# A change to a kernel

A Trainium2 kernel in Tile. Each change is traced through the code before it is run; then its result is given, and at the end why.

## The inputs

From the reference program:

~~~python
D_MODEL = 1024
BATCH = 1
SEQ = 512
DEPTH = 2
CTX_LEN = 256
GRID_W = 64
D_FF = 2816
N_MOD = 9
EPS = 1e-6
ROPE_BASE = 10000.0
Q_BLOCK = 128
MLA_HEADS = 8
MLA_NOPE = 64
MLA_ROPE = 32
MLA_V = 64
MLA_Q_LORA = 384
MLA_KV_LORA = 256
CONV_CH = 512
CONV_WIDTH = 31
HEAD_DIM = 64
GQA_HEADS = 8
GQA_KV_HEADS = 2
NA_HEADS = 8
WIN_H = 8
WIN_W = 16
EVEN_KV_COLS = MLA_KV_LORA + MLA_ROPE
EVEN_CONV_OFF = EVEN_KV_COLS + MLA_Q_LORA
EVEN_COLS = EVEN_CONV_OFF + 2 * CONV_CH
GQA_KV_W = GQA_KV_HEADS * HEAD_DIM
GQA_Q_W = GQA_HEADS * HEAD_DIM
NA_W = NA_HEADS * HEAD_DIM
ODD_KV_COLS = 2 * GQA_KV_W + 2 * NA_W
ODD_COLS = ODD_KV_COLS + GQA_Q_W + NA_W
MIX_OUT = MLA_HEADS * MLA_V + CONV_CH
kernel_name = "hybrid_conv_mla_gqa_natten_dit_block"
_drawn_inputs = setup_inputs
def setup_inputs(seed: int = 0) -> dict:
    key = jax.random.key(seed)
    k_x, k_c, k_ctx, k_cc, k_layers = jax.random.split(key, 5)
    inputs = {
        "x": jax.random.normal(k_x, (BATCH, SEQ, D_MODEL), jnp.float32),
        "c": jax.random.normal(k_c, (BATCH, D_MODEL), jnp.float32),
        "ctx": jax.random.normal(k_ctx, (BATCH, CTX_LEN, D_MODEL), jnp.float32),
        "c_ctx": jax.random.normal(k_cc, (D_MODEL,), jnp.float32),
    }
    layer_keys = jax.random.split(k_layers, DEPTH)
    for i in range(DEPTH):
        inputs.update(_layer_params(layer_keys[i], i))
    return inputs
def setup_inputs(seed=0):
    import zlib
    import numpy as np
    out = dict(_drawn_inputs(seed))
    spreads = {}
    factors = {'ctx': 3.265,
     'l0_mod_b': 3.49,
     'l0_ffn1_norm': 8.0,
     'l0_mix_norm': 8.0,
     'l0_mla_q_norm': 8.0,
     'l0_mla_w_uq': 3.418,
     'l0_mla_kv_norm': 8.0,
     'l0_mla_q_gain': 8.0,
     'l0_mla_k_gain': 8.0,
     'l0_conv_glu_b': 29.136,
     'l0_conv_dw_b': 30.141,
     'l0_conv_ln_g': 41.557,
     'l0_conv_ln_b': 38.529,
     'l0_ffn2_norm': 8.0,
     'l1_mod_b': 4.047,
     'l1_ffn1_norm': 8.0,
     'l1_mix_norm': 8.0,
     'l1_gqa_q_gain': 26.163,
     'l1_gqa_k_gain': 8.0,
     'l1_na_q_gain': 8.0,
     'l1_na_k_gain': 8.0,
     'l1_na_rpb': 57.869,
     'l1_ffn2_norm': 31.92}
    for name, (base, spread) in spreads.items():
        noise = np.random.default_rng([zlib.crc32(name.encode()), seed]).standard_normal(out[name].shape)
        drawn = base * np.exp(spread * noise) if base else spread * noise
        out[name] = __import__('jax').numpy.asarray(drawn.astype(out[name].dtype))
    for name, factor in factors.items():
        out[name] = (out[name] * factor).astype(out[name].dtype)
    return out
~~~

## The kernel

This version passes the check below. Parts that the changes do not touch are left out, as marked.

~~~python
from contextlib import ExitStack
import numpy as np
import concourse.bass as bass
import concourse.tile as tile
from concourse import mybir
F32 = mybir.dt.float32
F32R = mybir.dt.float32r
AF = mybir.ActivationFunctionType
ALU = mybir.AluOpType
AX = mybir.AxisListType
D = 1024
DFF = 2816
NF = DFF // 128
NL = 512
NC = 256
NT = NL + NC
# ... lines 17 to 21 left out
CW = NL + NC + 15
C1 = NL + 15
MLA_SCALE = 96.0 ** -0.5
HD_SCALE = 64.0 ** -0.5
NEG = -1.0e30
LNREG = ((0, 512, 0), (512, 768, C1))
# ... lines 28 to 35 left out
QNP = (0, 0, 0)
Q3 = 0
QN_E = lambda nc: nc.vector
# ... lines 39 to 45 left out
QTV = True
ROPE_E = lambda nc, i: nc.vector
DT = (0, 0, 0, 0, 0, 0, 99, 0)
PT = (0, 0, 0, 0, 0, 0, 99, 0)
TAPT = (0, 2, 4, 5)
PTAPT = (0, 2, 4)
LR, LT, LV = 2, 4, 7
ORD = "SLXTRHMUVB"
HD = 0
NLATE = 3
# ... lines 56 to 61 stand in the diff
BA = 1
SPLIT = (0, 1, 2, 4)
QUART = (2, 4, 6, 7)
QUART6 = (2, 4, 5, 6)
_COLS = {}
def _cols():
    if _COLS:
        return _COLS
    off = 0
    for name, n in (
        ("modb0", 72), ("modb1", 72), ("nrm0", 24), ("nrm1", 24), ("sel", 8), ("sel4", 4),
        ("kvg", 2), ("qg", 3), ("gq96", 1), ("gk96", 1), ("glub", 8), ("dw", 124), ("dwb", 4),
        ("lng", 4), ("lnb", 4), ("gkr", 32), ("gqr", 32), ("cosm", 64), ("sinm", 64),
        ("gqq", 64), ("gqk", 64), ("naq", 64), ("nak", 64), ("cosh", 128), ("sinh", 128),
        ("ident", 128),
# ... lines 77 to 81 left out
class Kern:
    def __init__(self, tc, es, ins, out, dbg=None):
# ... lines 84 to 88 left out
        self.nc = tc.nc
        self.I = ins
        self.out = out
        self.dbg = dbg or {}
        self.uid = 0
        self.pdn = 0
        pool = lambda n, b, **k: es.enter_context(tc.tile_pool(name=n, bufs=b, **k))
        const = pool("const", 1)
        self.wr = pool("wr", 2)
        self.mr = pool("mr", 2)
# ... lines 99 to 106 stand in the diff
        nc = self.nc
        cols = _cols()
        self.sT = const.tile([128, 8, 32], F32, name="sT")
        nc.sync.dma_start(self.sT, ins["cT"])
        nc.scalar.activation(self.sT, self.sT, AF.Silu)
        self.small = const.tile([128, cols["_n"][0]], F32, name="small")
        nc.scalar.dma_start(self.small, ins["small"])
        self.sl = pool("sl", 1)
        self.rb = const.tile([128, NT], F32, name="rb")
# ... lines 116 to 121 stand in the diff
        nc.vector.memset(self.ones, 1.0)
        self.epst = const.tile([128, 1], F32, name="epst")
        nc.vector.memset(self.epst, EPS)
        self.identr = const.tile([128, 128], F32R, name="identr")
        nc.vector.tensor_copy(self.identr, self.col("ident"))
        self.gcomb = const.tile([128, 1], F32, name="gcomb")
        self.nagq = const.tile([128, 64], F32, name="nagq")
        self.evflip = 0
    def col(self, name):
        o, n = _cols()[name]
        return self.small[:, o:o + n]
# ... lines 133 to 135 left out
    def area(self, tag):
        w = AREA_D if tag[0] == "D" else AREA
        return self.sl.tile([128, w], F32, name=self.nm(tag + "_"), tag=tag)
    def rows(self, tags, w, n=8, per=2):
        if isinstance(tags, str):
            tags = [tags + str(i) for i in range(4)]
        ts = [self.area(t) for t in tags[:(n + per - 1) // per]]
        return [ts[i // per][:, (i % per) * w:(i % per + 1) * w] for i in range(n)]
    def t768(self):
        return self.tmp.tile([128, CW + 1], F32, name=self.nm("t"), tag="t")[:, :NT]
    def mt(self):
        return self.mr.tile([128, 1024], F32, name=self.nm("m"), tag="m")
    def stat(self, n):
        if n <= 8:
            return self.sts.tile([128, 8], F32, name=self.nm("sm"), tag="sm")[:, :n]
        return self.st.tile([128, 96], F32, name=self.nm("st"), tag="st")[:, :n]
    def pda(self):
        return self.psa.tile([128, 1024], F32, name=self.nm("pa"), tag="pa")
    def pdb(self):
        return self.psb.tile([128, 1024], F32, name=self.nm("pb"), tag="pb")
    def pd(self):
        self.pdn += 1
        return self.pdb() if self.pdn % 3 == 0 else self.pda()
    def p1(self):
        return self.pss.tile([128, 512], F32, name=self.nm("p1"), tag="p1")
    def mm(self, out, l, r, st, sp):
        self.nc.tensor.matmul(out, l.bitcast(F32R), r.bitcast(F32R), start=st, stop=sp)
    def mmf(self, out, l, r, st, sp):
        self.nc.tensor.matmul(out, l, r, start=st, stop=sp)
    def tt(self, o, a, b, op, e=None):
        (e or self.nc.vector).tensor_tensor(o, a, b, op=op)
    def stt(self, o, a, s, b, op0, op1):
        self.nc.vector.scalar_tensor_tensor(o, a, s, b, op0=op0, op1=op1)
# ... lines 169 to 172 left out
    def unit(self, src, n, pin=lambda i: i, r=None):
        r = self.raw(src, n) if r is None else r
        hi = self.ws.tile([128, 1024], F32R, name=self.nm("wh"), tag="wh")[:, :n]
        lo = self.ws.tile([128, 1024], F32R, name=self.nm("wl"), tag="wl")[:, :n]
        pin(self.nc.scalar.copy(hi, r))
        pin(self.nc.vector.tensor_tensor(lo, r, hi.bitcast(F32), op=ALU.subtract))
        return hi, lo
    def pcopy(self, o, a, s=1.0):
        self.nc.gpsimd.tensor_scalar(o, a, s, 1.0, op0=ALU.mult, op1=ALU.mult)
    def evac(self, o, a):
        self.evflip ^= 1
        if self.evflip:
            self.nc.scalar.copy(o, a)
        else:
            self.nc.vector.tensor_copy(o, a)
    def split(self, hi, lo, src, he="act"):
        hr = hi.bitcast(F32R)
        if he == "act":
            self.nc.scalar.copy(hr, src)
# ... lines 192 to 195 left out
        self.tt(lo.bitcast(F32R), src, hi, ALU.subtract)
    def rstd(self, ss, n, inv_n, mul=None, pin=lambda i: i):
        nc = self.nc
        v = self.stat(n)
        s = self.stat(n)
        r = self.stat(n)
        t = self.stat(n)
        if isinstance(inv_n, float):
            inv_n = [(lambda a: a, inv_n)]
        for sl, iv in inv_n:
            pin(nc.vector.tensor_scalar(sl(v), sl(ss), iv, EPS, op0=ALU.mult, op1=ALU.add))
        pin(nc.scalar.activation(s, v, AF.Sqrt))
        pin(nc.vector.reciprocal(r, s))
        pin(nc.vector.scalar_tensor_tensor(t, r, -0.5, v, op0=ALU.mult, op1=ALU.mult))
        pin(nc.vector.tensor_tensor(t, t, r, op=ALU.mult))
        pin(nc.vector.scalar_tensor_tensor(r, t, 1.5, r, op0=ALU.add, op1=ALU.mult))
        if mul is not None:
            pin(nc.vector.tensor_scalar(r, r, mul, None, op0=ALU.mult))
        return r
    def rb_from_acc(self, inv_n, nt, t0=0):
        for f in self.rb_steps(inv_n, nt, lambda i: i, self.t768, t0):
            f()
    def rb_steps(self, inv_n, nt, pin, buf, t0=0):
# ... lines 219 to 237 left out
        st = [f0, f1]
# ... lines 239 to 270 left out
    def mod_dve(self):
# ... lines 272 to 296 left out
        st = {}
# ... lines 298 to 350 left out
    def prep(self, d, lat_only, pin=None):
        for a, b, v in self.segs(lat_only):
            s = self.am[:, d, v:v + 1]
            if pin:
                hi, x = self.xh[d][:, a:b], self.xv[d][:, a:b]
# ... lines 356 to 360 left out
    def prep_rows(self, lat_only):
        W = 514 if lat_only else 770
        self.xh = self.rows("B", W)
        self.xl = self.rows("C", W)
    def prep_shift(self, L, m, lat_only):
        W = 514 if lat_only else 770
# ... lines 367 to 373 left out
    def ffn(self, win, wout, lat_only, after, mid=None, late=None, fill=(), raws=(), split=None):
        nc = self.nc
        nt = NL if lat_only else NT
        W = nt + 2
# ... lines 378 to 389 left out
        self.slots = 2 * NF + 8 * len(CHUNKS) - 2
        if lat_only:
            v2 = lambda p: p.rearrange("p (b n) -> p b n", b=2)[:, :, :256]
            r2 = lambda p: p[:, :512].rearrange("p (b n) -> p b n", b=2)
        else:
            v2 = lambda p: p[:, :768]
            r2 = lambda p: p
        pt = {}
# ... lines 398 to 506 left out
    def sweep(self, src, off, N, kper, tiles, first=None):
        nd = (len(tiles) + 1) // 2
        pds = [self.pd() for _ in range(nd)]
        pt = [pds[i // 2][:, (i % 2) * 512:(i % 2) * 512 + N] for i in range(len(tiles))]
        kept = []
        def part(k, kn, w, ts_):
            wh, wl = w
            for kk in range(kn):
                ws = slice(kk * N, (kk + 1) * N)
                for t in ts_:
                    ts = slice(t * 128, (t + 1) * 128)
                    for j, (h, w) in enumerate(((self.hh, wh), (self.hl, wh), (self.hh, wl))):
                        self.mm(pt[t], h[k + kk][:, ts], w[:, ws], k + kk == 0 and j == 0, k + kk == 7 and j == 2)
        for k in range(0, 8, kper):
            kn = min(kper, 8 - k)
            kept.append((k, kn, self.unit(src[:, off + k * N:off + (k + kn) * N], kn * N)))
            part(*kept[-1], tiles[:first])
        if first is not None:
            for a in kept:
                part(*a, tiles[first:])
        return pt
    def up_tile(self, ps, hi, lo, t, ws, c0, N):
        n = len(ws)
        ts = slice(t * 128, (t + 1) * 128)
        for k in range(n):
            wh, wl = ws[k]
            for j, (h, w) in enumerate(((hi, wh), (lo, wh), (hi, wl))):
                self.mm(ps[:, :N], h[k][:, ts], w[:, c0:c0 + N], k == 0 and j == 0, k == n - 1 and j == 2)
    def pin(self, ins):
        self.tc.keep_in_program_order(ins)
    def flow(self, items, wo, pre):
        nc = self.nc
        pin = self.pin
        st = {}
# ... lines 541 to 543 left out
        N = len(items)
        for i in range(N + LV):
            for o in ORD:
                if o == "B" and i + BA < N or o == "S" and i == 0:
                    for b in range(0 if o == "S" else i + BA, i + BA + (o == "B")):
# ... lines 549 to 553 left out
                elif o == "T" and LT <= i < N + LT:
                    P, _, m = st[i - LT]
                    pt = self.pdb()
                    for k in range(m // 128):
                        ks = slice(k * 128, (k + 1) * 128)
                        pin(nc.tensor.transpose(pt[:, ks], P[:, ks], self.col("ident")))
                    PT = self.t768()
                    pin(nc.scalar.copy(PT[:, :m], pt[:, :m]))
                    st[i - LT] = PT
                elif o == "R" and LR <= i < N + LR:
                    P, sm, m = st[i - LR]
                    ri = self.stat(1)
                    pin(nc.vector.reciprocal(ri, sm))
                    pin(nc.gpsimd.tensor_scalar(P[:, :m], P[:, :m], ri, 1.0, op0=ALU.mult, op1=ALU.mult))
                elif o == "M" and i < N:
                    if bias[i] is not None:
                        pin(nc.vector.tensor_tensor(ps[:, 0:256], ps[:, 0:256], bias.pop(i), op=ALU.add))
                    nm = self.stat(1)
                    pin(nc.vector.tensor_reduce(nm, ps[:, :n], axis=AX.X, op=ALU.max, negate=True))
                    P = self.t768()
                    sm = self.stat(1)
                    pin(nc.scalar.activation(P[:, :n], ps[:, :n], AF.Exp, bias=nm, accum_out=sm))
                    st[i] = (P, sm, n)
                elif o == "V" and i >= LV:
                    put.append(items[i - LV][2](st.pop(i - LV)))
# ... lines 579 to 587 left out
                elif o == "U" and i in pre:
                    self.pre.append(self.unit(wo[len(self.pre)], 1024, pin))
                elif o == "X" and i < N:
# ... lines 591 to 594 left out
    def pair_values(self, PT, second, col, v0, v1):
        self.PTs.append(PT)
# ... lines 597 to 601 left out
        for kt in range(n):
            for i, v in enumerate((v0[kt], v1[kt])):
                self.pin(self.nc.tensor.matmul(self.po[i * 64:(i + 1) * 64, col:col + 128], v,
# ... lines 605 to 616 left out
        pv = po.rearrange("p (a n) -> p a n", a=n)
        self.pin(self.nc.vector.tensor_copy(ov[r, :, 0, :], pv[0:64]))
        self.pin(self.nc.vector.tensor_copy(ov[r, :, 1, :], pv[64:128]))
    def rope_tables(self, gname, cname, sname, n, h):
        T = self.t768()[:, :4 * n * h].rearrange("p (i t j) -> p i t j", i=4, t=n)
        g = self.col(gname)
        cs = self.col(cname).rearrange("p (t j) -> p t j", t=n)
        sn = self.col(sname).rearrange("p (t j) -> p t j", t=n)
        g1 = g[:, :h].unsqueeze(1).broadcast_to((128, n, h))
        g2 = g[:, h:2 * h].unsqueeze(1).broadcast_to((128, n, h))
# ... lines 627 to 636 stand in the diff
            for k in range(8):
                ks = slice(k * 128, (k + 1) * 128)
                for i, (w, x) in enumerate(((wh, self.hh), (wh, self.hl), (wl, self.hh))):
                    for a, b in ((0, 512), (512, 768)):
                        self.mm(p[:, a:b], w[:, ks], x[k][:, a:b], k == 0 and i == 0, k == 7 and i == 2)
        sg = self.t768()
        gb = self.col("glub")
        nc.scalar.activation(sg, pp[1][:, :768], AF.Sigmoid, bias=gb[:, 4 + c:5 + c])
        yl = self.yb[c][:, 15:527].rearrange("p (r w) -> p w r", r=8)
        self.stt(yl, pp[0][:, 0:512].rearrange("p (w r) -> p w r", r=8), gb[:, c:c + 1],
                 sg[:, 0:512].rearrange("p (w r) -> p w r", r=8), ALU.add, ALU.mult)
        self.stt(self.yb[c][:, 15 + C1:15 + C1 + NC], pp[0][:, 512:768], gb[:, c:c + 1], sg[:, 512:768], ALU.add, ALU.mult)
    def conv_taps(self, c, lo, hi, pool, pin=lambda i: i):
# ... lines 650 to 652 left out
        dw = self.col("dw")[:, c * 31:(c + 1) * 31]
        for w in range(lo, hi):
            yw = y[:, w:w + CW]
            if w == 0:
                pin(nc.scalar.activation(cv, yw, AF.Identity, bias=self.col("dwb")[:, c:c + 1], scale=dw[:, 0:1]))
            elif pool:
                t = self.ctmp or self.mt()[:, :CW]
                pin(nc.gpsimd.tensor_scalar(t, yw, dw[:, w:w + 1], 1.0, op0=ALU.mult, op1=ALU.mult))
                pin(nc.gpsimd.tensor_tensor(cv, cv, t, op=ALU.add))
            else:
                pin(nc.vector.scalar_tensor_tensor(cv, yw, dw[:, w:w + 1], cv, op0=ALU.mult, op1=ALU.add))
    def conv_ln(self):
# ... lines 665 to 667 left out
        def mean(a, b, o):
# ... lines 669 to 671 left out
            def f():
                for c in range(4):
                    y = cv[c][:, o:o + b - a]
                    pin(nc.vector.scalar_tensor_tensor(y, mu, -1.0 / 512, y, op0=ALU.mult, op1=ALU.add))
            return f
        def sq(c):
            t = self.acc if c == 0 else self.mt()
            for a, b, o in LNREG:
                pin(nc.scalar.activation(t[:, a:b], cv[c][:, o:o + b - a], AF.Square))
            if c:
                pin(nc.gpsimd.tensor_tensor(self.acc, self.acc, t[:, :NT], op=ALU.add))
        def scale(c):
# ... lines 684 to 686 left out
        rb = self.rb_steps(1.0 / 512, NT, pin, self.mt)
        mm = lambda i: (rb[i](), rb[i + 1])[1]
        st = [lambda r=r: mean(*r) for r in LNREG]
        st += [lambda c=c: sq(c) for c in range(4)]
        st += [lambda: mm(0), lambda: None, lambda: mm(2), lambda: mm(4)]
        st += [lambda c=c: scale(c) for c in range(4)]
        return st
    def conv_act(self):
        nc = self.nc
        ops = []
        for c0, th, tl in ((0, "E0", "E1"), (2, "D2", "D3")):
            ss = []
            for c in (c0, c0 + 1):
                z = self.cv[c]
                s = self.t768()
                g = self.col("lng")[:, c:c + 1]
                bb = self.col("lnb")[:, c:c + 1]
                nc.scalar.activation(s[:, 0:512].rearrange("p (w r) -> p r w", r=8),
                                     z[:, 0:512].rearrange("p (r w) -> p r w", r=8), AF.Silu, bias=bb, scale=g)
                nc.scalar.activation(s[:, 512:768], z[:, C1:C1 + 256], AF.Silu, bias=bb, scale=g)
                ss.append(s)
            hi = self.rows([th], NT, 2)
            lo = self.rows([tl], NT, 2)
            for i in range(2):
                self.split(hi[i], lo[i], ss[i], CONVHI)
                ops.append((hi[i], lo[i]))
        return ops
    def even_mixer(self):
        nc = self.nc
        self.yb = self.rows(["D0", "D1"], YW, 4)
# ... lines 717 to 729 stand in the diff
            nc.vector.tensor_copy(natA[t], pt[t][:, 0:256])
            nc.vector.tensor_copy(kr[:, t, :], pt[t][:, 256:288])
# ... lines 732 to 741 stand in the diff
        d3 = [(3, w) for w in range(TAPS3, 31)]
        def taps(i):
            for q, n in ((pq, PT[i]), (tq, DT[i])):
# ... lines 745 to 787 stand in the diff
            p = self.pd()
            self.up_tile(p, ckh, ckl, t, wk, 0, 512)
            self.up_tile(p[:, 512:1024], ckh, ckl, t, wk, 512, 512)
            (nc.scalar.copy if EVB[1] else nc.vector.tensor_copy)(K[t][:, :, 0:64], h8(p[:, 0:512]))
            nc.scalar.copy(V[t], p[:, 512:1024])
            sq = self.t768()
            nc.scalar.activation(sq[:, 0:512], p[:, 0:512], AF.Square)
            if i == 0:
                sK = self.stat(16)
            nc.vector.tensor_reduce(sK[:, i * 8:i * 8 + 8], h8(sq[:, 0:512]), axis=AX.X, op=ALU.add)
# ... lines 798 to 818 stand in the diff
            p = (self.p1() if pin == self.pin else self.pdb())[0:96, 0:384]
            nat, hi, lo = (K, kth, ktl) if j < 2 else (Q, qth, qtl)
            t0 = (j % 2) * 3
            cs = slice(t0 * 128, t0 * 128 + 384)
            hi, lo = hi[:, cs], lo[:, cs]
            for t in range(3):
                pin(nc.tensor.transpose(p[:, t * 128:(t + 1) * 128], nat[t0 + t][:, h, :], self.col("ident")))
            g = self.gcomb[0:96, :] if j < 2 else self.ones[0:96, 0:1]
            if HI_ACT:
                pin(nc.scalar.activation(hi.bitcast(F32R), p, AF.Copy, scale=g))
            else:
                pin(nc.vector.tensor_scalar(hi.bitcast(F32R), p, g, None, op0=ALU.mult))
            f = lambda: pin(nc.vector.scalar_tensor_tensor(lo.bitcast(F32R), p, g, hi, op0=ALU.mult, op1=ALU.subtract))
# ... lines 832 to 879 stand in the diff
                if 0 not in orow:
                    orow[0] = self.rows(["E2", "E3"], NT, 4)
                hi, lo = orow[0][j], orow[0][2 + j]
            else:
                hi, lo = self.rows([("D0", "D1")[j - 2]], NT, 2)
            pin(nc.scalar.copy(hi.bitcast(F32R), O[j]))
            pin(nc.vector.tensor_tensor(lo.bitcast(F32R), O[j], hi, op=ALU.subtract))
            return hi, lo
        orow = {}
        def mk(h, t):
            gs, n = (((0, 512, 0), (512, 768, 512)), 768) if t < 4 else (((512, 768, 0),), 256)
            kt0, nk = (0, 6) if t < 4 else (4, 2)
            def S():
                kth, ktl, qth, qtl = (b[0:96, :] for b in bufs[h % 3])
                ts = slice(t * 128, (t + 1) * 128)
                s = self.pda()
                for j, (q, k) in enumerate(((qth, kth), (qtl, kth), (qth, ktl))):
                    for a, b, o in gs:
                        self.pin(nc.tensor.matmul(s[:, o:o + b - a], q[:, ts].bitcast(F32R), k[:, a:b].bitcast(F32R),
                                                  start=j == 0, stop=j == 2))
                return s
            def V_(PT):
                vs = [V[kt0 + kt][:, h * 64:(h + 1) * 64] for kt in range(nk)]
                self.pair_values(PT, t % 2, (t // 2) * 128, vs, vs)
# ... lines 904 to 911 stand in the diff
            if t in PTAPT and p3:
                w3 = p3.pop(0)[1]
                ex.append(lambda: self.conv_taps(3, w3, w3 + 1, True, self.pin))
            if 1 <= t <= 4 and h < 7:
                ex.append(lambda: quarter(h + 1, t - 1))
            if h * 6 + t in OSP:
                ex.append(lambda: done.update({OSP.index(h * 6 + t): osplit(OSP.index(h * 6 + t), self.pin)}))
            if h * 6 + t >= LN0 and ln and not tq and not p3:
# ... lines 920 to 927 stand in the diff
        for f in ln:
            f = f()
            if f:
                f()
        ops = [osplit(j) if j not in done else done[j] for j in range(4)]
        return ops + self.conv_act()
    def rope_q(self, x, T, nh):
        tm = [self.t768()[:, 0:nh * 32].rearrange("p (h j) -> p h j", h=nh) for _ in range(4)]
        x1, x2 = x[:, :, 0:32], x[:, :, 32:64]
        e = (self.nc.vector, self.nc.gpsimd, self.nc.vector, self.nc.gpsimd)
        for i, y in enumerate((x1, x2, x1, x2)):
            self.tt(tm[i], y, T[i].unsqueeze(1).broadcast_to((128, nh, 32)), ALU.mult, e[i])
        self.tt(x1, tm[0], tm[1], ALU.subtract)
        self.tt(x2, tm[2], tm[3], ALU.add, self.nc.gpsimd)
    def head_stats(self, src, dst, sq, nh):
        self.nc.scalar.activation(sq[:, :nh * 64], src, AF.Square)
        self.nc.vector.tensor_reduce(dst, sq[:, :nh * 64].rearrange("p (h e) -> p h e", h=nh), axis=AX.X, op=ALU.add)
    def odd_mixer(self):
        nc = self.nc
        A0, A1, D2, D3, E2, E3 = (self.area(n) for n in ("A0", "A1", "D2", "D3", "E2", "E3"))
        h8 = lambda a: a.rearrange("p (h e) -> p h e", h=8)
        cq = [h8(A0[:, 512 * t:512 * (t + 1)]) for t in range(3)] + [h8(A1[:, 0:512])]
        ck = A1[:, 512:1280].rearrange("p (t h e) -> p t h e", t=6, h=2)
        nkr = [self.area(n)[:, 0:1536] for n in ("A2", "A3")]
        nk = [h8(a[:, 512 * t:512 * (t + 1)]) for a in nkr for t in range(3)]
        nqr = [D2[:, 0:1536], D3[:, 0:512]]
        nv = self.rows(["D0", "D1"], 512, 6, 3)
        nq = [h8(D2[:, 512 * t:512 * (t + 1)]) for t in range(3)] + [h8(D3[:, 0:512])]
        cv = D3[:, 512:1280].rearrange("p (t n) -> p t n", t=6)
        bias = self.rows(["E0", "E1"], 384, 8, 4)
        v64 = E2[:, 0:1536].rearrange("p (t n) -> p t n", t=3)
        mask = E3[:, 0:1024].rearrange("p (b y) -> p b y", b=4)
        nc.scalar.dma_start(mask, self.I["mask"].rearrange("p (b y) -> p b y", b=4))
        for h in range(8):
            nc.scalar.dma_start(bias[h], self.I["rpbT"][:, h * 384:(h + 1) * 384])
        W = self.I["wodd"]
        hv = lambda a, n: a.rearrange("p (h e) -> p h e", h=n)
        pt = self.sweep(W, 0, 512, 2, range(4))
        sq_ = self.stat(32)
        for t in range(4):
            nc.vector.tensor_copy(cq[t], hv(pt[t], 8))
            self.head_stats(pt[t], sq_[:, t * 8:(t + 1) * 8], self.t768(), 8)
        pt = self.sweep(W, 4096, 256, 4, range(6))
        sk_ = self.stat(12)
        for t in range(6):
            nc.vector.tensor_copy(ck[:, t], hv(pt[t][:, 0:128], 2))
            nc.scalar.copy(cv[:, t], pt[t][:, 128:256])
            self.head_stats(pt[t][:, 0:128], sk_[:, t * 2:(t + 1) * 2], self.t768(), 2)
        rq = self.rstd(sq_, 32, 1.0 / 64, HD_SCALE)
        rk = self.rstd(sk_, 12, 1.0 / 64)
        T = self.rope_tables("gqk", "cosh", "sinh", 4, 32)
        self.tt(ck, ck, rk.rearrange("p (t h) -> p t h", t=6).unsqueeze(3).broadcast_to((128, 6, 2, 64)), ALU.mult)
        for t in range(4):
            self.rope_q(ck[:, t], [T[:, i, t, :] for i in range(4)], 2)
        self.tt(ck[:, 4:6], ck[:, 4:6], self.col("gqk").unsqueeze(1).unsqueeze(1).broadcast_to((128, 2, 2, 64)), ALU.mult)
        T = self.rope_tables("gqq", "cosh", "sinh", 4, 32)
        for t in range(4):
            self.tt(cq[t], cq[t], rq[:, t * 8:(t + 1) * 8].unsqueeze(2).broadcast_to((128, 8, 64)), ALU.mult)
            self.rope_q(cq[t], [T[:, i, t, :] for i in range(4)], 8)
        self.tt(self.nagq, self.col("naq"), self.col("nak"), ALU.mult)
        pt = self.sweep(W, 6144, 512, 2, range(6))
        snk = self.stat(48)
        for t in range(6):
            nc.vector.tensor_copy(nk[t], hv(pt[t], 8))
            self.head_stats(pt[t], snk[:, t * 8:(t + 1) * 8], self.t768(), 8)
        rnk = self.rstd(snk, 48, 1.0 / 64)
        for t in range(6):
            self.tt(nk[t], nk[t], rnk[:, t * 8:(t + 1) * 8].unsqueeze(2).broadcast_to((128, 8, 64)), ALU.mult, NKE(nc))
            self.tt(nk[t], nk[t], self.nagq.unsqueeze(1).broadcast_to((128, 8, 64)), ALU.mult, NKE(nc))
        pt = self.sweep(W, 10240, 512, 2, range(6))
        for t in range(6):
            self.evac(nv[t], pt[t])
# ... lines 1000 to 1004 left out
        for g in range(2):
            kd.append([self.t768() for _ in range(2)])
            kdv = [k.rearrange("p (t r e) -> p t r e", t=6, r=2) for k in kd[g]]
            src = ck[:, :, g, :].unsqueeze(2).broadcast_to((128, 6, 2, 64))
            nc.scalar.copy(kdv[0].bitcast(F32R), src)
            self.tt(kdv[1].bitcast(F32R), src, kdv[0], ALU.subtract)
        gk = {}
        def gq_split(h, pin):
            gk[h] = self.ws.tile([128, 1024], F32R, name=self.nm("wh"), tag="wh")[:, 0:512]
            pv = gk[h].rearrange("p (t s e) -> p t s e", t=4, s=2)
            hs = slice(h * 64, (h + 1) * 64)
            xs = ((slice(0, 3), A0[:, 0:1536].rearrange("p (t n) -> p t n", t=3)[:, :, hs]), (slice(3, 4), A1[:, 0:512].rearrange("p (t n) -> p t n", t=1)[:, :, hs]))
            for ts, x in xs:
                pin(nc.gpsimd.tensor_scalar(pv[:, ts, 0, :], x, 1.0, 1.0, op0=ALU.mult, op1=ALU.mult))
            def f():
                for ts, x in xs:
                    pin(nc.vector.tensor_tensor(pv[:, ts, 1, :], x, pv[:, ts, 0, :].bitcast(F32), op=ALU.subtract))
            return f
        def gq_T(h, pin):
            p = self.p1()
            for t in range(4):
                pin(nc.tensor.transpose(p[:, t * 128:(t + 1) * 128].bitcast(F32R), gk[h][:, t * 128:(t + 1) * 128], self.identr))
            return lambda: pin((nc.vector.tensor_copy if QTV else nc.scalar.copy)(QT[h % 2].bitcast(F32R), p))
        for h in range(2):
            gq_split(h, plain)()
        pt = self.sweep(W, 14336, 512, 2, range(4))
        snq = self.stat(32)
        for t in range(4):
            nc.vector.tensor_copy(nq[t], hv(pt[t], 8))
            self.head_stats(pt[t], snq[:, t * 8:(t + 1) * 8], self.t768(), 8)
# ... lines 1035 to 1048 left out
        B2, C1, C2 = (self.area(n) for n in ("B2", "C1", "C2"))
# ... lines 1050 to 1052 left out
        B3, C3 = self.area("B3"), self.area("C3")
# ... lines 1054 to 1057 left out
        def na_split(h, j):
            if j == 0:
                pk[h] = [self.mr.tile([128, 1024], F32, name=self.nm("m"), tag="m") for _ in range(2)]
            kp, qp = pk[h]
            hs = slice(h * 64, (h + 1) * 64)
            if j < 2:
                kv = kp[:, j * 384:(j + 1) * 384].rearrange("p (t s e) -> p t s e", t=3, s=2)
                x = nkr[j][:, :, hs]
                hi, lo = kv[:, :, 0, :], kv[:, :, 1, :]
            else:
# ... lines 1068 to 1071 left out
                hi, lo = qv[:, 0, ts], qv[:, 1, ts]
# ... lines 1073 to 1075 left out
        def na_quarter(h, j):
            kp, qp = pk[h]
# ... lines 1078 to 1100 left out
        def mkn(h, b):
# ... lines 1102 to 1114 left out
            def B():
                tm = self.tmq.tile([128, 256], F32, name=self.nm("tm"), tag="tm")
# ... lines 1117 to 1125 left out
        def osplit(j, pin=plain):
            if j not in done:
# ... lines 1128 to 1131 left out
                hi, lo = orow[n // 3][n % 3], orow[n // 3][3 + n % 3]
# ... lines 1133 to 1141 left out
        def add(it, ex):
# ... lines 1143 to 1146 left out
        for h in range(8):
# ... lines 1148 to 1151 left out
            for i, q in enumerate(seq):
# ... lines 1153 to 1155 left out
                ex = []
# ... lines 1157 to 1195 left out
    def build(self):
        nc = self.nc
        I = self.I
# ... lines 1199 to 1202 left out
        for _ in range(8):
# ... lines 1204 to 1292 left out
def _rope(dim):
# ... lines 1294 to 1297 left out
    col = (t % 64).astype(np.float32)
# ... lines 1299 to 1303 left out
def _rpb_table(rpb):
    H = rpb.shape[0]
    T = np.zeros((128, H, 48, 8), rpb.dtype)
# ... lines 1307 to 1312 left out
def _mask():
    m = np.full((128, 4, 32, 8), NEG, np.float32)
    st = (0, 8, 24, 32)
    for b in range(4):
        for c in range(16):
            col = 16 * b + c
# ... lines 1319 to 1417 left out
~~~

## The check

Each version is built for the chip and then run in the instruction-level simulator with its race detector on. The run must end, and the outputs must be finite and agree with the reference within bounds. A version can fail by a data race, a semaphore race, a deadlock, NaN or inf, wrong values, a read of memory that it has not written, or a refusal by the build. The simulator fills memory that was never written with NaN and refuses most reads of bytes that still belong to an earlier tile. Tile gives a tile its slot at its first write; tiles of one tag take their slots in the order in which the code first writes them, while other ready work may be reordered; a deadlock over slots is found when the kernel is built. The race detector takes semaphore waits and drains, with what follows from them, as order. Queue order serves between TensorE's matmuls and transposes, except in the row-tile case below; on another engine it does not order a compute instruction's write after an earlier compute instruction's read, whatever the distance. It also counts as data races, when nothing orders them, two engines on one PSUM bank and 32-partition quadrant, reads included; two matmuls from different row tiles of one tiling mode into one bank and quadrant; and two Pool instructions in which different Q7 cores both read or both write the same 16 partitions, the cores being counted from each operand's start partition. A wait on an engine's compute instruction covers its earlier compute instructions. Most reads of SBUF or PSUM bytes last written under another tensor's name are refused, padding included.

## Change 1, to the kernel above

~~~diff
--- before.py
+++ after.py
@@ -56,6 +56,7 @@
 D0 = 4
 RBD = 5
 RBW = 1
+CST = ("","","KC","","","012345","A","")
 EVB = (0, 1)
 NQA = ()
 RAWD = (0, 5)
@@ -99,8 +100,8 @@
         self.ws = pool("ws", 3)
         self.tmp = pool("tmp", 8)
         self.tmq = pool("tmq", 3)
-        self.st = pool("st", 8)
-        self.sts = pool("sts", 24)
+        self.st = pool("st", 7)
+        self.sts = pool("sts", 18)
         self.psa = pool("psa", 2, space=bass.MemoryType.PSUM)
         self.psb = pool("psb", 1, space=bass.MemoryType.PSUM)
         self.pss = pool("pss", 2, space=bass.MemoryType.PSUM)
@@ -116,6 +117,7 @@
         self.acc = const.tile([128, NT], F32, name="acc")
         self.mod = [const.tile([128, 72, 2], F32, name=f"mod{i}") for i in range(2)]
         self.xs4 = const.tile([128, 32], F32, name="xs4")
+        self.kr = const.tile([128, 192], F32, name="kr")
         self.am = const.tile([128, 8, 2], F32, name="am")
         self.hg = const.tile([128, 8, 2], F32, name="hg")
         self.ones = const.tile([128, 128], F32, name="ones")
@@ -627,10 +629,12 @@
         for i, (a, b) in enumerate(((g1, cs), (g2, sn), (g1, sn), (g2, cs))):
             self.tt(T[:, i, :, :], b, a, ALU.mult)
         return T
-    def conv_unit(self, c):
+    def conv_unit(self, c, steps):
         nc = self.nc
         pp = []
         for gu in range(2):
+            for f in steps[gu]:
+                f()
             wh, wl = self.unit(self.I["wconv"][c * 2 + gu], 1024)
             p = self.pd()
             pp.append(p)
@@ -717,13 +721,16 @@
         self.cv = self.rows(["D2", "D3"], CW, 4)
         E0, E1, E2 = (self.area(n) for n in ("E0", "E1", "E2"))
         natB = [E0[:, 384 * t:384 * (t + 1)] for t in range(4)] + [E1[:, 384 * t:384 * (t + 1)] for t in range(2)]
-        natA = [E1[:, 768 + 256 * t:1024 + 256 * t] for t in range(3)] + [E2[:, 256 * t:256 * (t + 1)] for t in range(3)]
-        kr = E2[:, 768:960].rearrange("p (t n) -> p t n", t=6)
-        self.ctmp = self.area("A3")[:, :CW]
+        natA = [E2[:, 256 * t:256 * (t + 1)] for t in range(6)]
+        kr = self.kr.rearrange("p (t n) -> p t n", t=6)
+        self.ctmp = None
         for c in range(4):
             for a, b in ((0, 15), (527, 542), (YW - 15, YW)):
                 nc.vector.memset(self.yb[c][:, a:b], 0.0)
         self.tt(self.gcomb[:, :], self.col("gq96"), self.col("gk96"), ALU.mult)
+        h8 = lambda a: a.rearrange("p (h e) -> p h e", h=8)
+        hv = lambda a: a.rearrange("p (h e) -> p h e", e=96)
+        v2 = lambda a, i: a.rearrange("p (t i) -> p t i", i=2)[:, :, i]
         pt = self.sweep(self.I["wA"], 0, 288, 3, range(6), 4)
         sA = self.stat(12)
         for t in range(6):
@@ -732,10 +739,90 @@
             junk = self.t768()
             nc.scalar.activation(junk[:, :256], pt[t][:, 0:256], AF.Square, accum_out=sA[:, 2 * t:2 * t + 1])
             nc.scalar.activation(junk[:, 256:288], pt[t][:, 256:288], AF.Square, accum_out=sA[:, 2 * t + 1:2 * t + 2])
-        v2 = lambda a, i: a.rearrange("p (t i) -> p t i", i=2)[:, :, i]
         rA = self.rstd(sA, 12, [(lambda a: v2(a, 0), 1.0 / 256), (lambda a: v2(a, 1), 1.0 / 32)])
         for t in range(6):
             self.pcopy(natA[t], natA[t], rA[:, 2 * t:2 * t + 1])
+        self.tt(kr, kr, v2(rA, 1).unsqueeze(2).broadcast_to((128, 6, 32)), ALU.mult)
+        pt = self.sweep(self.I["wB"], 0, 384, 2, range(6))
+        sB = self.stat(6)
+        for t in range(6):
+            (nc.scalar.copy if EVB[0] else nc.vector.tensor_copy)(natB[t], pt[t])
+            junk = self.t768()
+            nc.scalar.activation(junk[:, :384], pt[t], AF.Square, accum_out=sB[:, t:t + 1])
+        rB = self.rstd(sB, 6, 1.0 / 384)
+        for t in range(6):
+            nc.scalar.activation(natB[t], natB[t], AF.Copy, scale=rB[:, t:t + 1])
+        def lora_t(nat, hi, lo, k, gn):
+            p = self.pd()
+            for t in range(6):
+                nc.tensor.transpose(p[:, t * 128:(t + 1) * 128], nat[t][:, k * 128:(k + 1) * 128], self.col("ident"))
+            g = self.col(gn)[:, k:k + 1]
+            nc.scalar.activation(hi[k].bitcast(F32R), p[:, :768], AF.Copy, scale=g)
+            self.stt(lo[k].bitcast(F32R), p[:, :768], g, hi[k], ALU.mult, ALU.subtract)
+        def rope(x, T, u, nh):
+            tm = [self.t768()[:, 0:nh * 64].rearrange("p (t h s j) -> p t h s j", t=2, h=nh, s=2) for _ in range(2)]
+            for i in range(2):
+                for s_ in range(2):
+                    self.tt(tm[i][:, :, :, s_, :], x[:, :, :, s_ * 16:s_ * 16 + 16],
+                            T[:, 2 * i + s_, 2 * u:2 * u + 2, :].unsqueeze(2).broadcast_to((128, 2, nh, 16)), ALU.mult)
+            self.tt(x[:, :, :, 0:16], tm[0][:, :, :, 0, :], tm[0][:, :, :, 1, :], ALU.subtract)
+            self.tt(x[:, :, :, 16:32], tm[1][:, :, :, 0, :], tm[1][:, :, :, 1, :], ALU.add)
+        def krope():
+            gk = self.col("gkr")
+            self.tt(kr[:, 4:6, :], kr[:, 4:6, :], gk.unsqueeze(1).broadcast_to((128, 2, 32)), ALU.mult)
+            T = self.rope_tables("gkr", "cosm", "sinm", 4, 16)
+            tm = [self.t768()[:, 0:64].rearrange("p (t j) -> p t j", t=4) for _ in range(4)]
+            x1, x2 = kr[:, 0:4, 0:16], kr[:, 0:4, 16:32]
+            for i, x in enumerate((x1, x2, x1, x2)):
+                self.tt(tm[i], x, T[:, i, :, :], ALU.mult)
+            self.tt(x1, tm[0], tm[1], ALU.subtract)
+            self.tt(x2, tm[2], tm[3], ALU.add)
+        cq6 = self.rows(["A0", "A1", "A2"], NT, 6)
+        cqh, cql = cq6[:3], cq6[3:]
+        gq = self.col("gqr")
+        qs = {}
+        def q_tile(t):
+            u, i = t // 2, t % 2
+            if t == 0:
+                qs["a"] = [self.area(n)[:, 0:1536] for n in ("E0", "E1", "A3")]
+                qs["w"] = [self.unit(self.I["wuq"][k], 768) for k in range(3)]
+                qs["T"] = self.rope_tables("gqr", "cosm", "sinm", 4, 16)
+            T = qs["T"]
+            qp = qs["a"][u].rearrange("p (t h e) -> p t h e", t=2, e=96)
+            qn, qr = qp[:, :, :, 0:64], qp[:, :, :, 64:96]
+            if i == 0:
+                qs["s"] = self.stat(32)
+            sQ = qs["s"]
+            p = self.pd()
+            self.up_tile(p, cqh, cql, t, qs["w"], 0, 512)
+            self.up_tile(p[:, 512:768], cqh, cql, t, qs["w"], 512, 256)
+            nc.scalar.copy(qp[:, i, :, 0:64], h8(p[:, 0:512]))
+            nc.scalar.copy(qp[:, i, :, 64:96], h8(p[:, 512:768]))
+            sq = self.t768()
+            nc.scalar.activation(sq, p[:, 0:768], AF.Square)
+            nc.vector.tensor_reduce(sQ[:, i * 8:i * 8 + 8], h8(sq[:, 0:512]), axis=AX.X, op=ALU.add)
+            nc.vector.tensor_reduce(sQ[:, 16 + i * 8:24 + i * 8], h8(sq[:, 512:768]), axis=AX.X, op=ALU.add)
+            if i == 0:
+                return
+            rQ = self.rstd(sQ, 32, [(lambda a: a[:, 0:16], 1.0 / 64), (lambda a: a[:, 16:32], 1.0 / 32)], MLA_SCALE)
+            rv = lambda a, n: a.rearrange("p (t h) -> p t h", t=2).unsqueeze(3).broadcast_to((128, 2, 8, n))
+            self.tt(qr, qr, rv(rQ[:, 16:32], 32), ALU.mult)
+            if u == 2:
+                self.tt(qr, qr, gq.unsqueeze(1).unsqueeze(1).broadcast_to((128, 2, 8, 32)), ALU.mult)
+            else:
+                rope(qr, T, u, 8)
+            self.tt(qn, qn, rv(rQ[:, 0:16], 64), ALU.mult)
+        ck4 = []
+        def ck_t():
+            ck4.extend(self.rows(["E3", "A0"], NT, 4))
+            for k in range(2):
+                lora_t(natA, ck4[:2], ck4[2:], k, "kvg")
+        def cq_t():
+            for k in range(3):
+                lora_t(natB, cqh, cql, k, "qg")
+        steps = {"K": krope, "C": cq_t, "A": ck_t}
+        for t in range(6):
+            steps[str(t)] = lambda t=t: q_tile(t)
         tq = [(c, w) for c in (0, 2) for w in range(31)]
         pq = [(1, w) for w in range(31)] + [(3, w) for w in range(TAPS3E)]
         p3 = [(3, w) for w in range(TAPS3E, TAPS3)]
@@ -745,43 +832,15 @@
                 for c, w in q[:n]:
                     self.conv_taps(c, w, w + 1, q is pq)
                 del q[:n]
-        self.conv_unit(0)
-        self.conv_unit(1)
-        taps(0)
-        self.conv_unit(2)
-        taps(1)
-        self.conv_unit(3)
-        taps(2)
-        pt = self.sweep(self.I["wB"], 0, 384, 2, range(6))
-        sB = self.stat(6)
-        for t in range(6):
-            (nc.scalar.copy if EVB[0] else nc.vector.tensor_copy)(natB[t], pt[t])
-            junk = self.t768()
-            nc.scalar.activation(junk[:, :384], pt[t], AF.Square, accum_out=sB[:, t:t + 1])
-        rB = self.rstd(sB, 6, 1.0 / 384)
-        for t in range(6):
-            nc.scalar.activation(natB[t], natB[t], AF.Copy, scale=rB[:, t:t + 1])
-        taps(3)
-        taps(4)
-        cq6 = self.rows("B", NT, 6)
-        ck4 = self.rows(["B3", "C3"], NT, 4)
+        for c in range(4):
+            self.conv_unit(c, [[steps[x] for x in CST[2 * c + g]] for g in range(2)])
+            taps(c)
         ckh, ckl = ck4[:2], ck4[2:]
-        cqh, cql = cq6[:3], cq6[3:]
-        def lora_t(nat, hi, lo, n, gn):
-            for k in range(n):
-                p = self.pd()
-                for t in range(6):
-                    nc.tensor.transpose(p[:, t * 128:(t + 1) * 128], nat[t][:, k * 128:(k + 1) * 128], self.col("ident"))
-                g = self.col(gn)[:, k:k + 1]
-                nc.scalar.activation(hi[k].bitcast(F32R), p[:, :768], AF.Copy, scale=g)
-                self.stt(lo[k].bitcast(F32R), p[:, :768], g, hi[k], ALU.mult, ALU.subtract)
-        lora_t(natA, ckh, ckl, 2, "kvg")
-        hv = lambda a: a.rearrange("p (h e) -> p h e", e=96)
-        Ka = [self.area(n)[:, 0:1536] for n in ("A0", "A1", "A2")]
+        Ka = [self.area(n)[:, 0:1536] for n in ("A1", "A2", "C2")]
         K = [hv(a[:, i * 768:(i + 1) * 768]) for a in Ka for i in range(2)]
+        Q = [hv(a[:, i * 768:(i + 1) * 768]) for a in qs["a"] for i in range(2)]
         V = self.rows("C", 512, 6, 3)
         wk = [self.unit(self.I["wukv"][k], 1024) for k in range(2)]
-        h8 = lambda a: a.rearrange("p (h e) -> p h e", h=8)
         Kp = [a.rearrange("p (t h e) -> p t h e", t=2, e=96) for a in Ka]
         for t in range(6):
             i = t % 2
@@ -798,21 +857,9 @@
             if i:
                 rK = self.rstd(sK, 16, 1.0 / 64)
                 kn = Kp[t // 2][:, :, :, 0:64]
-                self.tt(kn, kn, rK.rearrange("p (t h) -> p t h", t=2).unsqueeze(3).broadcast_to((128, 2, 8, 64)), ALU.mult, QN_E(nc))
-        lora_t(natB, cqh, cql, 3, "qg")
-        taps(5)
-        self.tt(kr, kr, v2(rA, 1).unsqueeze(2).broadcast_to((128, 6, 32)), ALU.mult)
-        gk = self.col("gkr")
-        self.tt(kr[:, 4:6, :], kr[:, 4:6, :], gk.unsqueeze(1).broadcast_to((128, 2, 32)), ALU.mult)
-        T = self.rope_tables("gkr", "cosm", "sinm", 4, 16)
-        tm = [self.t768()[:, 0:64].rearrange("p (t j) -> p t j", t=4) for _ in range(4)]
-        x1, x2 = kr[:, 0:4, 0:16], kr[:, 0:4, 16:32]
-        for i, x in enumerate((x1, x2, x1, x2)):
-            self.tt(tm[i], x, T[:, i, :, :], ALU.mult)
-        self.tt(x1, tm[0], tm[1], ALU.subtract)
-        self.tt(x2, tm[2], tm[3], ALU.add)
-        for t in range(6):
+                self.tt(kn, kn, rK.rearrange("p (t h) -> p t h", t=2).unsqueeze(3).broadcast_to((128, 2, 8, 64)), ALU.mult)
             self.evac(K[t][:, :, 64:96], kr[:, t, :].unsqueeze(1).broadcast_to((128, 8, 32)))
+        taps(4)
         bufs = [self.rows(["B3", "C3"], NT, 4)]
         def quarter(h, j, pin=self.pin):
             kth, ktl, qth, qtl = (b[0:96, :] for b in bufs[h % 3])
@@ -832,48 +879,13 @@
             if pin == self.pin and LO_LATER:
                 return f
             f()
-        Qa = [self.area(n)[:, 0:1536] for n in ("E0", "E1", "C2")]
-        Q = [hv(a[:, i * 768:(i + 1) * 768]) for a in Qa for i in range(2)]
-        for j in range(2):
+        for j in (2, 3, 0, 1):
             quarter(0, j, lambda i: i)
-        ws = [self.unit(self.I["wuq"][k], 768) for k in range(3)]
-        T = self.rope_tables("gqr", "cosm", "sinm", 4, 16)
-        gq = self.col("gqr")
-        for u in range(3):
-            qp = Qa[u].rearrange("p (t h e) -> p t h e", t=2, e=96)
-            qn, qr = qp[:, :, :, 0:64], qp[:, :, :, 64:96]
-            sQ = self.stat(32)
-            for i in range(2):
-                t = u * 2 + i
-                p = self.pda()
-                self.up_tile(p, cqh, cql, t, ws, 0, 512)
-                self.up_tile(p[:, 512:768], cqh, cql, t, ws, 512, 256)
-                nc.scalar.copy(Q[t][:, :, 0:64], h8(p[:, 0:512]))
-                nc.scalar.copy(Q[t][:, :, 64:96], h8(p[:, 512:768]))
-                sq = self.t768()
-                nc.scalar.activation(sq, p[:, 0:768], AF.Square)
-                nc.vector.tensor_reduce(sQ[:, i * 8:i * 8 + 8], h8(sq[:, 0:512]), axis=AX.X, op=ALU.add)
-                nc.vector.tensor_reduce(sQ[:, 16 + i * 8:24 + i * 8], h8(sq[:, 512:768]), axis=AX.X, op=ALU.add)
-            rQ = self.rstd(sQ, 32, [(lambda a: a[:, 0:16], 1.0 / 64), (lambda a: a[:, 16:32], 1.0 / 32)], MLA_SCALE)
-            rv = lambda a, n: a.rearrange("p (t h) -> p t h", t=2).unsqueeze(3).broadcast_to((128, 2, 8, n))
-            self.tt(qr, qr, rv(rQ[:, 16:32], 32), ALU.mult)
-            if u == 2:
-                self.tt(qr, qr, gq.unsqueeze(1).unsqueeze(1).broadcast_to((128, 2, 8, 32)), ALU.mult)
-                self.tt(qn, qn, rv(rQ[:, 0:16], 64), ALU.mult, nc.gpsimd if QNP[u] else None)
-                continue
-            tm = [self.t768()[:, 0:512].rearrange("p (t h s j) -> p t h s j", t=2, h=8, s=2) for _ in range(2)]
-            for i in range(2):
-                for s_ in range(2):
-                    self.tt(tm[i][:, :, :, s_, :], qr[:, :, :, s_ * 16:s_ * 16 + 16],
-                            T[:, 2 * i + s_, 2 * u:2 * u + 2, :].unsqueeze(2).broadcast_to((128, 2, 8, 16)), ALU.mult, ROPE_E(nc, i))
-            self.tt(qr[:, :, :, 0:16], tm[0][:, :, :, 0, :], tm[0][:, :, :, 1, :], ALU.subtract)
-            self.tt(qr[:, :, :, 16:32], tm[1][:, :, :, 0, :], tm[1][:, :, :, 1, :], ALU.add)
-            self.tt(qn, qn, rv(rQ[:, 0:16], 64), ALU.mult, nc.gpsimd if QNP[u] else None)
         taps(6)
         tq += d3
         self.ctmp = None
         ln = self.conv_ln()
-        O = self.rows(["B2", "A3"], NT, 4)
+        O = self.rows(["B2", "A0"], NT, 4)
         done = {}
         def osplit(j, pin=lambda i: i):
             if j < 2:
@@ -904,8 +916,6 @@
                 if t == 5:
                     return self.put_heads(O[h // 2], h, 0, 384, True)
             ex = []
-            if Q3 and h == 0 and t == 0:
-                ex.append(lambda: quarter(0, 3))
             if t in TAPT and tq and (tq[0][0] != 3 or not p3):
                 c, w = tq.pop(0)
                 ex.append(lambda: self.conv_taps(c, w, w + 1, False, self.pin))
@@ -920,8 +930,6 @@
                 ex.append(ln.pop(0))
             return S, n, V_, ex
         bufs += [self.rows(t, NT, 4) for t in (["B0", "B1"], ["E2", "E3"])]
-        for j in range(2, 3 if Q3 else 4):
-            quarter(0, j, lambda i: i)
         self.flow([mk(h, t) for h in range(8) for t in range(6)], self.I["wo0"], PRE)
         for c, w in tq:
             self.conv_taps(c, w, w + 1, False)
~~~

### Trace

1. The diff, hunk by hunk.
- `CST` is added: eight strings, indexed `2 * c + g`.
- Pool `st` goes from 8 to 7 buffers, `sts` from 24 to 18.
- Const tile `kr` [128, 192] F32 is added.
- `conv_unit` takes `steps` and runs `steps[gu]` before each of its two weight units.
- `natA` moves wholly into E2, `kr` into the const tile, and `ctmp` becomes None.
- The wB sweep, `krope`, `cq_t`, `q_tile`, `ck_t` come earlier. `cq6` is in A0-A2, Q in E0, E1, A3, `ck4` in E3, A0.
- The conv loop replaces the old sequence. `Ka` is in A1, A2, C2.
- `kr` is evacuated inside the K/V loop, and `taps(4)` follows.
- The old Q block goes, and the head-0 quarters run in order 2, 3, 0, 1.
- `O` moves to B2, A0, and the `Q3` branches are removed.

2. Space. `kr` costs 768 bytes per partition. One `st` tile gives back 384 and six `sts` tiles give 6 × 32 = 192, so the net is +192 bytes at those sizes. The total cannot be formed, because the lines giving AREA are left out. Growth is small.

3. Are seven `st` slots enough? `rstd` takes v, s, r, t beside its input. `q_tile` needs sQ plus four, 5 in all. In `odd_mixer`, `sq_` and `sk_` are both live during the first `rstd`: 2 + 4 = 6. In the second, `rq`, `sk_` and four new tiles make 6. Seven covers both. `sts` in the flow holds `sm` for about three items plus `nm` and `ri`, and late in it the four `rstd` tiles of `conv_ln`, well under 18; `sB` with its `rstd` takes 5.

4. Step placement. c=0 runs none. c=1, g=0 runs "K" then "C". c=2, g=1 runs "0" to "5". c=3, g=0 runs "A". `krope` needs `kr` already scaled by `rA`; `self.tt(kr, kr, v2(rA, 1)...` is emitted right after `rstd`. `cq_t` needs `natB`, scaled by `rB` before the loop. `q_tile` needs `cqh`/`cql`, written in "C". `ck_t` needs `natA`, scaled by `pcopy`. Every producer precedes its consumer.

5. Are A0-A3 and E3 free while the conv units still read `hh` and `hl`? The lines that place them are left out. `odd_mixer` writes A0-A3, D, E0-E3 around its sweeps and takes B2, C1, C2, B3, C3 only after the last, so `hh`/`hl` are consistent with B and C. The new early tiles avoid B and C. `V` takes C0 and C1 (six rows, three per area) and `Ka` takes C2, both after `conv_unit(3)`. No overlap.

6. Reused areas. The E0/E1 tiles of `natB` are last read by the "C" transposes; `qs["a"]` first writes E0 in step "0", after that. `cq6` has rows 0-1 in A0, 2-3 in A1, 4-5 in A2, and its last reader is `up_tile` in step "5". `ck4` writes E3 and A0 in step "A", later. `Ka` writes A1 and A2 later still. `O` in A0 follows `ckl`'s last read in the K/V loop. `bufs[2]` in E2/E3 follows `natA` and `ckh`. Each successor is emitted after its predecessor's last reader, so the tile releases order them.

7. Weight slots. `qs["w"]` holds all three `wh` and all three `wl` slots until step "5". Could `conv_unit` need a fourth meanwhile? `for f in steps[gu]: f()` stands before `wh, wl = self.unit(...)`, and the g=0 unit's matmuls are already emitted. The g=1 unit waits only for step "5" matmuls. That closes it.

8. PSUM slots. In c=2, `pp[0]` stays live through six `q_tile` calls, being read only by the closing `self.stt(yl, pp[0]...` and the `self.stt` after it. `pa` has two slots, `pb` one, and every third `pd()` takes `pb`. If `pp[0]` sat in `pb`, a later `q_tile` would want `pb` before it is freed, and `sg` (tag "t") would queue behind that tile's `sq`: a cycle. Let P be `pdn` on entry. wA adds 3, wB 3, conv 0 adds 2, "C" adds 3, conv 1 adds 2, so 13. `pp[0]` is call P + 14. With P ≡ 0 it is call 14, in `pa`; the q tiles are 15 (`pb`), 16, 17 (`pa`), 18 (`pb`), 19, 20 (`pa`), and `pp[1]` is 21 (`pb`). One `pa` slot remains and rotates, so nothing blocks. With P ≡ 2, `pp[0]` is call 16, again `pa`. Only P ≡ 1 makes the cycle. Any earlier `pd()` calls lie in omitted lines, so P is not known; no printed line makes it 1.

9. "t" slots. `qs["T"]` holds one of 8; each `q_tile` adds `sq`, and `rope` adds two. `krope` uses T plus four. `sg` is requested after the q tiles finish. Eight suffice.

10. Shapes. `qp` splits 1536 as 2 × 8 × 96. `p[:, 512:768]` through `h8` gives 8 × 32, matching `64:96`. `rope` uses 8 × 64 = 512 = 2 × 8 × 2 × 16. `natA` reaches 6 × 256 = 1536, a width also sliced from E2 in `odd_mixer`. `kr` is 6 × 32 = 192, all written by the six copies.

11. Pool taps. With `ctmp` None, `self.mt()[:, :CW]` yields 783 of 1024 columns, written by Pool `tensor_scalar` and read by Pool `tensor_tensor` on the same partitions. Both operands are SBUF, as the Trainium skill requires of GpSimd. The two `m` slots rotate with releases, so a rewrite waits for the earlier read. `DT` and `PT` are 0 at 0-5 and 99 at 6, so removing `taps(5)` drops nothing.

12. K and quarters. `evac(K[t][:, :, 64:96], ...)` sits at loop level and covers all six t. Quarters 2 and 3 read Q, complete by step "5"; 0 and 1 read K after the loop. `bufs[0]` in B3/C3 is first written after `conv_unit(3)`. The arithmetic and scale factors are those of the removed block.

13. Weighing. No printed line gives a certain fault. The riskiest new access is `pp[0]` held across six `q_tile` allocations; the rotation in `pd()` closes it unless P ≡ 1 mod 3. Next come the reused A and E areas, closed by emission order. The forecast is a pass, with a slot deadlock at build as the main remaining risk.

Verdict before the run: it passes the check (chance of passing: 76 in 100).

### Result

The version passed the check.

## Why change 1 passed

A near version deadlocked:

~~~text
DeadlockException: Deadlock detected!
Tile C2_777_6400 (needed by I-6534, InstTensorCopy from kernel.py::187) is waiting for a slot of tag 'C2' of pool 'sl' (bufs=1); all of that tag's slots are held by C2_589_5048.
Tile A1_775_6398 (needed by I-6434, InstTensorCopy from kernel.py::187) is waiting for a slot of tag 'A1' of pool 'sl' (bufs=1); all of that tag's slots are held by A1_681_5639.
Tile A2_776_6399 (needed by I-6484, InstTensorCopy from kernel.py::187) is waiting for a slot of tag 'A2' of pool 'sl' (bufs=1); all of that tag's slots are held by A2_682_5640.
[cut]
~~~

From that version to this one:

~~~diff
--- before.py
+++ after.py
@@ -57,5 +57,5 @@
 RBD = 5
 RBW = 1
-CST = ("", "", "KC", "0", "1", "23", "45", "A")
+CST = ("","","KC","","","012345","A","")
 EVB = (0, 1)
 NQA = ()
~~~

The easiest place to break is the weight pool. `pool("ws", 3)` gives tags "wh" and "wl" three slots each, and step "0" fills both with `qs["w"] = [self.unit(self.I["wuq"][k], 768) for k in range(3)]`. They are read until step "5".

In this version `"012345"` runs whole, before the g=1 unit of c=2, so that unit's fourth "wh" tile waits only on matmuls already written.

The near version puts "0" before the g=1 unit of c=1 and "1", "23", "45" around later conv units. That unit then needs a slot still held by `wuq`. Its `pp[1]` cannot be written, and step "2"'s `p`, three `pd()` calls later and so always in the same tag, queues behind it, because tiles of one tag are first written in code order. Step "2" never reads `wuq`, so the slots never free.

The message shows the fallout: new A1, A2 and C2 tiles, which fit `Ka`, wait on A1_681 and A2_682, likely `cq6`, and on C2_589, likely held by unfinished conv reads. The "wh" edge is not in the cut message. The slot order is Tile's rule; the counts come from the code. No program was built, so nothing reached a chip.

The trace in hindsight. Step 7 decided it: it asked whether `conv_unit` needs a fourth "wh" while `qs["w"]` holds three, and closed it by `for f in steps[gu]: f()` standing before the unit with all six tiles in one step string. Step 13 ranked `pp[0]` as riskiest instead; the near run, by the code, broke at the weight slots. Step 8's counts recompute: 3+3+2+3+2 = 13, so `pp[0]` is call P + 14. Its cycle at P ≡ 1 is real in the code, so the pass settles that P is not 1 mod 3. Step 2 rested on the unseen AREA, step 5 on the unseen placing of `hh`/`hl`; the pass settles both for this build.

To carry over. When work that holds every slot of a weight tag is interleaved with other users of that tag, check that no other unit is requested between its first load and its last reader.
